# A change to a kernel

A Trainium2 kernel in Tile for eight cores. Each change is traced through the code before it is run; then its result is given, and at the end why.

## The inputs

From the reference program:

~~~python
D_MODEL = 2048
BATCH = 1
SEQ = 256
DEPTH = 1
N_MEM = 256
MLSTM_WIDTH = D_MODEL // 2
MLSTM_HEADS = 4
MLSTM_HEAD_DIM = MLSTM_WIDTH // MLSTM_HEADS
MLSTM_CHUNK = 64
CONV_WIDTH = 4
ATTN_WIDTH = D_MODEL - MLSTM_WIDTH
ATTN_HEAD_DIM = 128
ATTN_HEADS = ATTN_WIDTH // ATTN_HEAD_DIM
DILATED_PATTERNS = ((128, 1), (512, 4), (2048, 16))
ATTN_BLOCK = 128
REL_BUCKETS = 32
REL_MAX_DISTANCE = 2048
XATTN_HEADS = 4
XATTN_HEAD_DIM = D_MODEL // XATTN_HEADS
FFN_HIDDEN = -(-8 * D_MODEL // (3 * 256)) * 256
DEEPNORM_ALPHA = (2 * DEPTH) ** 0.25
DEEPNORM_BETA = (8 * DEPTH) ** -0.25
LN_EPS = 1e-5
IN_SPLITS = (MLSTM_WIDTH, MLSTM_WIDTH, MLSTM_WIDTH, MLSTM_WIDTH, MLSTM_HEADS, MLSTM_HEADS,
             ATTN_WIDTH, ATTN_WIDTH, ATTN_WIDTH)
IN_WIDTH = sum(IN_SPLITS)
kernel_name = "hymba_mlstm_dilated_attn_deepnorm"
_drawn_inputs = setup_float32
def setup_float32(seed: int = 0) -> dict:
    key = jax.random.key(0)
    ks = jax.random.split(key, 24)
    nrm = lambda k, shape, scale: jax.random.normal(k, shape, jnp.float32) * scale
    beta = DEEPNORM_BETA
    col_scales = (1.0, 1.0, beta, 1.0, 1.0, 1.0, 1.0, 1.0, beta)
    col_scale = jnp.concatenate([jnp.full((n,), s, jnp.float32) for n, s in zip(IN_SPLITS, col_scales)])
    x = nrm(ks[0], (BATCH, SEQ, D_MODEL), 1.0)
    mem = nrm(ks[1], (BATCH, N_MEM, D_MODEL), 1.0)
    w_in = nrm(ks[2], (DEPTH, D_MODEL, IN_WIDTH), D_MODEL ** -0.5) * col_scale
    forget_init = jnp.tile(jnp.linspace(3.0, 6.0, MLSTM_HEADS, dtype=jnp.float32)[None], (DEPTH, 1))
    gate_b = jnp.concatenate([nrm(ks[3], (DEPTH, MLSTM_HEADS), 0.1),
                              forget_init + nrm(ks[4], (DEPTH, MLSTM_HEADS), 0.1)], axis=-1)
    conv_w = nrm(ks[5], (DEPTH, CONV_WIDTH, 2 * MLSTM_WIDTH), CONV_WIDTH ** -0.5)
    conv_b = nrm(ks[6], (DEPTH, 2 * MLSTM_WIDTH), 0.02)
    mh_g = 1.0 + nrm(ks[7], (DEPTH, MLSTM_WIDTH), 0.02)
    rel_bias = nrm(ks[8], (REL_BUCKETS, ATTN_HEADS), 0.5)
    w_out = nrm(ks[9], (DEPTH, D_MODEL, D_MODEL), D_MODEL ** -0.5) * beta
    xq = nrm(ks[10], (DEPTH, D_MODEL, D_MODEL), D_MODEL ** -0.5)
    xk = nrm(ks[11], (DEPTH, D_MODEL, D_MODEL), D_MODEL ** -0.5)
    xv = nrm(ks[12], (DEPTH, D_MODEL, D_MODEL), D_MODEL ** -0.5) * beta
    xo = nrm(ks[13], (DEPTH, D_MODEL, D_MODEL), D_MODEL ** -0.5) * beta
    w1 = nrm(ks[14], (DEPTH, D_MODEL, FFN_HIDDEN), D_MODEL ** -0.5)
    w3 = nrm(ks[15], (DEPTH, D_MODEL, FFN_HIDDEN), D_MODEL ** -0.5)
    w2 = nrm(ks[16], (DEPTH, FFN_HIDDEN, D_MODEL), FFN_HIDDEN ** -0.5) * beta
    ln_g = 1.0 + nrm(ks[17], (DEPTH, 3, D_MODEL), 0.02)
    ln_b = nrm(ks[18], (DEPTH, 3, D_MODEL), 0.02)
    return {"x": x, "mem": mem, "w_in": w_in, "gate_b": gate_b, "conv_w": conv_w, "conv_b": conv_b,
            "mh_g": mh_g, "rel_bias": rel_bias, "w_out": w_out, "xq": xq, "xk": xk, "xv": xv,
            "xo": xo, "w1": w1, "w3": w3, "w2": w2, "ln_g": ln_g, "ln_b": ln_b}
def setup_float32(seed=0):
    import zlib
    import numpy as np
    out = dict(_drawn_inputs(seed))
    spreads = {}
    factors = {'conv_b': 8.0, 'mh_g': 8.0, 'rel_bias': 3.089}
    for name, (base, spread) in spreads.items():
        noise = np.random.default_rng([zlib.crc32(name.encode()), seed]).standard_normal(out[name].shape)
        drawn = base * np.exp(spread * noise) if base else spread * noise
        out[name] = __import__('jax').numpy.asarray(drawn.astype(out[name].dtype))
    for name, factor in factors.items():
        out[name] = (out[name] * factor).astype(out[name].dtype)
    return out
def setup_inputs():
    return {k: jnp.asarray(v).astype(jnp.bfloat16) for k, v in setup_float32(0).items()}
~~~

## The kernel

This version passes the check below. Parts that the changes do not touch are left out, as marked.

~~~python
import math
import numpy as np
import ml_dtypes
from concourse import bass, mybir
from concourse.libnrt import PhysicalAddress, get_dma_mask_from_physical, logical_to_physical_core_id
BF = mybir.dt.bfloat16
F32 = mybir.dt.float32
ALU = mybir.AluOpType
ACT = mybir.ActivationFunctionType
AX = mybir.AxisListType
ALPHA = 2.0 ** 0.25
EPS = 1e-5
GROUPS = [list(range(8))]
ALL8 = ("core_a", "core_b", "hbm")
def input_shard_spec():
    return {
        "rel_bias": (None, ALL8),
        "w_out": (None, None, ALL8),
        "xk": (None, None, ALL8),
        "xv": (None, None, ALL8),
        "xo": (None, None, ALL8),
        "w1": (None, None, ALL8),
        "w3": (None, None, ALL8),
        "w2": (None, ALL8, None),
    }
def _buckets():
    d = np.arange(256)
    f = np.maximum(d, 1).astype(np.float32)
    lb = 16 + (np.log(f / np.float32(16)) / np.float32(math.log(128.0)) * np.float32(16)).astype(np.int32)
    return np.where(d < 16, d, np.minimum(lb, 31))
def _tables():
    bk = _buckets()
    onehot = np.zeros((32, 384), np.float32)
    for k in range(383):
        delta = 255 - k
        if delta >= 0:
            onehot[bk[delta], k] = 1.0
    p = np.arange(128)[:, None]
    u = np.arange(256)[None, :]
    delta = p + 128 - u
    cnt = ((delta >= 0) & (delta <= 128)).astype(np.float32)
    cnt += (delta >= 0) & (delta % 4 == 0)
    cnt += (delta >= 0) & (delta % 16 == 0)
    maskln = np.where(cnt > 0, np.log(np.maximum(cnt, 1.0)), -30000.0).astype(np.float32)
    uu = np.arange(384)[None, :]
    tri = (p <= uu - 128).astype(np.float32)
    ident = np.eye(128, dtype=np.float32)
    anti = ident[::-1].copy()
    hi = maskln.astype(ml_dtypes.bfloat16)
    lo = (maskln - hi.astype(np.float32)).astype(ml_dtypes.bfloat16)
    bfc = np.concatenate([ident, anti, tri], axis=1).astype(ml_dtypes.bfloat16)
    return np.concatenate([hi, lo], axis=1), bfc, onehot.astype(ml_dtypes.bfloat16)
def kernel(tc, ins, outs):
    nc = tc.nc
    out = outs[0]
    pid = nc.partition_id()
    hd = pid // 2
    jj = pid % 2
    mask_np, bfc_np, onehot_np = _tables()
    mask_d = nc.inline_tensor(mask_np, name="c_mask")
    bfc_d = nc.inline_tensor(bfc_np, name="c_bf")
    onehot_d = nc.inline_tensor(onehot_np, name="c_onehot")
    wrow_d = nc.dram_tensor("wrow_scratch", [1, 384], BF)
    from contextlib import ExitStack
    with ExitStack() as es:
        sb = es.enter_context(tc.sbuf_pool(name="sb", bufs=1))
        big = es.enter_context(tc.sbuf_pool(name="big", bufs=1))
        wk = es.enter_context(tc.sbuf_pool(name="wk", bufs=2))
        pacc = es.enter_context(tc.psum_pool(name="pacc", bufs=3))
        ptp = es.enter_context(tc.psum_pool(name="ptp", bufs=2))
        pst = es.enter_context(tc.psum_pool(name="pst", bufs=2))
        pkv = es.enter_context(tc.psum_pool(name="pkv", bufs=1))
        def kvs(shape, dt=F32):
            return pkv.tile(shape, dt, name="kv", tag="kv")
        def acc(shape, dt=F32):
            return pacc.tile(shape, dt, name="acc", tag="acc")
        def tps(shape, dt=BF):
            return ptp.tile(shape, dt, name="tp", tag="tp")
        def sps(shape, dt=F32):
            return pst.tile(shape, dt, name="st", tag="st")
        kP = sb.tile([128, 2, 2, 256], BF, name="kP")
        vP = sb.tile([128, 2, 2, 256], BF, name="vP")
        bufP = [sb.tile([128, 2048], BF, name=f"bufP{H}") for H in range(2)]
        bufQ = [sb.tile([128, 2048], BF, name=f"bufQ{H}") for H in range(2)]
        bufF = sb.tile([128, 4096], BF, name="bufF")
        stB = [sb.tile([8, 256], F32, name=f"stB{H}") for H in range(2)]
        rG = sb.tile([128, 4], F32, name="rG")
        yAll = [b[:].rearrange("p (r f) -> p r f", r=8) for b in bufQ]
        x1All = [b[:].rearrange("p (r k t) -> p r k t", r=8, k=2) for b in bufP]
        x2All = x1All
        oAll = [b[:].rearrange("p (r d t) -> p r d t", r=8, d=4) for b in bufQ]
        a2a = [b[:].rearrange("p (r f) -> p r f", r=8) for b in bufQ]
        fin = [bufF[:, H * 2048:(H + 1) * 2048].rearrange("p (r f) -> p r f", r=8) for H in range(2)]
        rM = bufF[:, 0:2316]
        shared = [t[:] for t in (kP, vP, bufF, rG, *bufP, *bufQ, *stB)]
        names = ["m0", "m1", "m2", "m3", "m4", "k", "v"]
        names += [f"{n}{H}" for n in ("y", "s0", "x1", "o", "s1", "x2", "a", "f") for H in range(2)]
        cc = es.enter_context(tc.collective(replica_groups=GROUPS, shared_outs=shared, sems=len(names)))
        sem_of = dict(zip(names, cc.sems))
        def gather(key, dst, src, pattern):
            inc = cc.remote_dma_broadcast_einops(dst, src, remote_sem=sem_of[key], repeat=pattern)
            cc.wait_inc(sem_of[key], inc, acquire=[dst])
        def pair_send(key, moves, acquire, to_self=False):
            sem = sem_of[key]
            incs = set()
            for arm in tc.SwitchCoreId([mybir.EngineType.Pool], n=128):
                rank = arm.logical % 8
                inc = 0
                for to in (rank ^ 1, rank) if to_self else (rank ^ 1,):
                    phys = logical_to_physical_core_id(arm.logical - rank + to, arm.node_id_4)
                    pa = PhysicalAddress.from_phys(phys, node_id=arm.node_id_4)
                    mask = get_dma_mask_from_physical(int(arm) % 128, phys)
                    for dst, src in moves(rank % 2):
                        cc.remote_dma(dst, src, remote_sem=sem, pid=pa.pnc, routing_id=pa.rid, dma_engine_mask=mask)
                        inc += bin(mask).count("1")
                incs.add(inc)
            (inc,) = incs
            cc.wait_inc(sem, inc, acquire=acquire)
        x_d = ins["x"][0]
        mem_d = ins["mem"][0]
        wi = ins["w_in"][0]
        bfc = sb.tile([128, 640], BF, name="bfc")
        nc.scalar.dma_start(out=bfc[:], in_=bfc_d[:, :])
        onehot = sb.tile([32, 384], BF, name="onehot")
        nc.scalar.dma_start(out=onehot[:], in_=onehot_d[:, :])
        relb = sb.tile([32, 1], BF, name="relb")
        nc.scalar.dma_start(out=relb[:], in_=ins["rel_bias"][:, :])
        gb = sb.tile([1, 8], BF, name="gb")
        nc.scalar.dma_start(out=gb[:], in_=ins["gate_b"][:, :])
        ident = bfc[:, 0:128]
        anti = bfc[:, 128:256]
        trib = bfc[:, 384:512]
        xr = big.tile([128, 2, 1024], BF, name="xr", offset=28800)
        for H in range(2):
            nc.sync.dma_start(out=xr[:, H, :], in_=x_d[H * 128:(H + 1) * 128, bass.ds(jj * 1024, 1024)])
        flight = []
        depth = [4]
        def load(out, in_):
            inst = nc.sync.dma_start(out=out, in_=in_)
            inst = getattr(inst, "ins", inst)
            if len(flight) >= depth[0]:
                tc.add_manual_dep(
                    inst, flight[-depth[0]].name, mybir.DependencyInfo(mybir.DependencyClass.Sync, mybir.DependencyReason.DATA), reason="paced loads"
                )
            flight.append(inst)
        def wload(name, src, cols, n, **kw):
            chunks = src.shape[0] // 128
            t = big.tile([128, chunks, cols], BF, name=name, **kw)
            v = src.rearrange("(c p) f -> p c f", p=128)
            for i in range(n):
                sl = slice(i * chunks // n, (i + 1) * chunks // n)
                load(t[:, sl, :], v[:, sl, :])
            return t
        def half(name, col, cols, n, **kw):
            return wload(name, wi[bass.ds(jj * 1024, 1024), col if isinstance(col, slice) else bass.ds(col, cols)], cols, n, **kw)
        wkm = half("wkm", hd * 256 + 1024, 256, 2, offset=0)
        wg = half("wg", slice(4096, 4104), 8, 1, offset=28672)
        wqm = half("wqm", hd * 256, 256, 2, offset=4096)
        rows = sb.tile([15, 256], BF, name="rows")
        cw, cb = ins["conv_w"][0], ins["conv_b"]
        nc.gpsimd.dma_start(out=rows[0:4, :], in_=cw[:, bass.ds(hd * 256, 256)])
        nc.gpsimd.dma_start(out=rows[4:5, :], in_=cb[:, bass.ds(hd * 256, 256)])
        nc.gpsimd.dma_start(out=rows[5:9, :], in_=cw[:, bass.ds(hd * 256 + 1024, 256)])
        nc.gpsimd.dma_start(out=rows[9:10, :], in_=cb[:, bass.ds(hd * 256 + 1024, 256)])
        nc.gpsimd.dma_start(out=rows[10:11, :], in_=ins["mh_g"][:, bass.ds(hd * 256, 256)])
        nc.gpsimd.dma_start(out=rows[11:13, :], in_=ins["ln_g"][0, 0:2, bass.ds(pid * 256, 256)])
        nc.gpsimd.dma_start(out=rows[13:15, :], in_=ins["ln_b"][0, 0:2, bass.ds(pid * 256, 256)])
        mask = sb.tile([128, 2, 256], BF, name="mask")
        nc.gpsimd.dma_start(out=mask[:], in_=mask_d.rearrange("p (a f) -> p a f", a=2))
        wqa = half("wqa", hd * 256 + 4104, 256, 2, offset=8192)
        wka = half("wka", hd * 256 + 5128, 256, 2, offset=12288)
        wva = half("wva", hd * 256 + 6152, 256, 2, offset=16384)
        wvm = half("wvm", hd * 256 + 2048, 256, 2, offset=20480)
        wom = half("wom", hd * 256 + 3072, 256, 2, offset=24576)
        xo_r = sb.tile([128, 2, 256], BF, name="xo_r")
        nc.sync.dma_start(out=xo_r[:], in_=x_d[:, bass.ds(pid * 256, 256)].rearrange("(b p) f -> p b f", p=128))
        rows2 = sb.tile([96, 128], BF, name="rows2")
        for i, n in enumerate(("ln_g", "ln_b")):
            nc.sync.dma_start(out=rows2[i * 48:(i + 1) * 48, :], in_=ins[n][0].rearrange("l (c p) -> (l c) p", p=128))
        memr = big.tile([128, 2, 2048], BF, name="memr", offset=41216)
        memv = mem_d.rearrange("(b p) f -> p b f", p=128)
        for b in range(2):
            for q in range(2):
                load(memr[:, b, q * 1024:(q + 1) * 1024], memv[:, b, q * 1024:(q + 1) * 1024])
        wxk = wload("wxk", ins["xk"][0], 256, 4, offset=57600)
        wxv = wload("wxv", ins["xv"][0], 256, 4, offset=65792)
        wout = wload("wout", ins["w_out"][0], 256, 4, offset=73984)
        wxq = wload("wxq", ins["xq"][0][:, bass.ds(hd * 512, 512)], 512, 8, offset=82176)
        wxo = wload("wxo", ins["xo"][0], 256, 4, offset=98560)
        warm = sb.tile([128, 512], BF, name="warm")
        nc.vector.memset(warm[:], 0.0)
        ones_bf = sb.tile([128, 128], BF, name="ones_bf")
        nc.vector.memset(ones_bf[:], 1.0)
        ones_w = sb.tile([128, 256], BF, name="ones_w")
        nc.vector.memset(ones_w[:], 1.0)
        half_bf = sb.tile([1, 128], BF, name="half_bf")
        nc.vector.memset(half_bf[:], 0.5)
        inv_bf = sb.tile([128, 128], BF, name="inv_bf")
        nc.vector.memset(inv_bf[:], 1.0 / 2048.0)
        ones_f = sb.tile([128, 128], F32, name="ones_f")
        nc.vector.memset(ones_f[:], 1.0)
        inv_f = sb.tile([8, 128], F32, name="inv_f")
        nc.vector.memset(inv_f[:], 1.0 / 2048.0)
        Tf = sb.tile([128, 512], F32, name="Tf")
        nc.vector.tensor_copy(Tf[:, 0:384], bfc[:, 256:640])
        nc.vector.tensor_copy(Tf[:, 384:512], ident)
        T = Tf[:, 0:384]
        identf = Tf[:, 384:512]
        I32 = mybir.dt.int32
        def rstd(pool, dst, var):
            shp = list(var.shape)
            t = pool.tile(shp, F32, name="rs_t")
            nc.vector.tensor_scalar(dst.bitcast(I32), var.bitcast(I32), -0.5, float(0x5F3759DF), op0=ALU.mult, op1=ALU.add)
            for _ in range(2):
                nc.vector.tensor_tensor(t[:], dst, dst, op=ALU.mult)
                nc.vector.scalar_tensor_tensor(t[:], t[:], -0.5, var, op0=ALU.mult, op1=ALU.mult)
                nc.vector.scalar_tensor_tensor(dst, t[:], 1.5, dst, op0=ALU.add, op1=ALU.mult)
        def one_by(func, name, after):
            t = sb.tile([128, 1], F32, name=name)
            nc.scalar.activation(t[:], after, func, scale=0.0, bias=0.0 if func == ACT.Exp else 1.0)
            return t
        def spin(n):
            sp_ = acc([128, 512])
            for i in range(n):
                nc.tensor.matmul(sp_[:], warm[:, 0:128], warm[:], start=(i == 0), stop=(i == n - 1))
# ... lines 226 to 233 left out
        xT = big.tile([128, 8, 2, 132], BF, name="xT", offset=32896)
        nc.vector.memset(xT[:, :, 0, 0:4], 0.0)
        for H in range(2):
# ... lines 237 to 242 left out
        xW = big.tile([128, 2, 8, 2, 64], BF, name="xW", offset=37120)
# ... lines 244 to 246 left out
        sM = mx_.tile([128, 2316], BF, name="sM")
        own = mx_.tile([128, 1292], BF, name="own")
        LK, LQ, LA, LV, LVM, LO, LEND = 0, 512, 780, 1292, 1548, 2060, 2316
        OQ, OA, OV, OO = 0, 268, 780, 1036
# ... lines 251 to 255 left out
        def q_win(s):
            ps = acc([128, 2, 2, 67])
            for d in range(2):
                for c in range(8):
                    nc.tensor.matmul(
                        ps[:, d], wqm[:, c, d * 128:(d + 1) * 128], xT[:, c, :, bass.ds(place[s] * 64 + 1, 67)],
                        start=(c == 0), stop=(c == 7),
                    )
            dst = sM[:, LQ:LA] if s else own[:, OQ:OA]
            nc.scalar.copy(dst, ps[:].rearrange("p d a b -> p (d a b)"))
        q_win(1)
        gps = sps([128, 2, 2])
        gbv = gb[:].rearrange("p (a b) -> p a b", a=2)[:, :, bass.ds(hd, 1)]
        for b in range(2):
            for c in range(8):
                rhs = wg[:, c, :].rearrange("p (a b) -> p a b", a=2)[:, :, bass.ds(hd, 1)]
                nc.tensor.matmul(gps[:, b, :], xT[:, c, b, 4:132], rhs, start=(c == 0), stop=False)
            nc.tensor.matmul(gps[:, b, :], half_bf[:], gbv, start=False, stop=True)
        sG = mx_.tile([128, 4], F32, name="sG")
        nc.vector.tensor_copy(sG[:], gps[:].rearrange("p a b -> p (a b)"))
        wr_ps = sps([1, 384])
        nc.tensor.matmul(wr_ps[:], relb[:], onehot[:], start=True, stop=True)
        wr = sb.tile([1, 384], BF, name="wr")
        nc.vector.tensor_copy(wr[:], wr_ps[:])
        nc.gpsimd.dma_start(out=wrow_d[:, :], in_=wr[:])
        btr = sb.tile([128, 256], BF, name="btr")
        toep = bass.AP(tensor=wrow_d, offset=0, ap=[[1, 128], [1, 256]])
        nc.gpsimd.dma_start(out=btr[:], in_=toep)
        pair_send("m0", lambda j: [(rG[:], sG[:]), (rM[:, LK:LQ], sM[:, LK:LQ])], [rM[:, LK:LQ], rG[:]])
        cols = sb.tile([128, 2, 15], F32, name="cols")
        tp = tps([128, 2, 16])
# ... lines 287 to 289 left out
        dg = mx_.tile([128, 2, 2, 5, 128], BF, name="dg")
# ... lines 291 to 294 left out
        mhg = mx_.tile([128, 2], F32, name="mhg")
        nc.vector.tensor_scalar(mhg[:], cols[:, :, 10], 0.5, None, op0=ALU.mult)
        Town = mx_.tile([128, 2, 2, 64], F32, name="Town")
# ... lines 298 to 300 left out
        q_win(0)
        pair_send("m1", lambda j: [(rM[:, LQ:LA], sM[:, LQ:LA])], [rM[:, LQ:LA]])
        for s in (1, 0):
            ps = acc([128, 2, 2, 128])
            for i, w in enumerate((wqa, wka)):
                for c in range(8):
                    nc.tensor.matmul(
                        ps[:, i], w[:, c, bass.ds(place[s] * 128, 128)], xT[:, c, :, 4:132], start=(c == 0), stop=(c == 7)
                    )
            dst = (sM[:, LA:LV] if s else own[:, OA:OV]).rearrange("p (i t) -> p i t", i=2)
            src = ps[:].rearrange("p i a b -> p i (a b)")
            nc.scalar.activation(dst[:, 0], src[:, 0], ACT.Copy, scale=128.0 ** -0.5)
            nc.scalar.copy(dst[:, 1], src[:, 1])
        for s in (1, 0):
            ps = acc([128, 2, 128])
            for b in range(2):
                for c in range(8):
                    nc.tensor.matmul(
                        ps[:, b], xT[:, c, b, 4:132], wva[:, c, bass.ds(place[s] * 128, 128)], start=(c == 0), stop=(c == 7)
                    )
            dst = sM[:, LV:LVM] if s else own[:, OV:OO]
            nc.scalar.copy(dst, ps[:].rearrange("p a b -> p (a b)"))
        pair_send("m2", lambda j: [(rM[:, LA:LVM], sM[:, LA:LVM])], [rM[:, LA:LVM]])
        ysend = mx_.tile([128, 2, 256], BF, name="ysend")
        kmT = mx_.tile([128, 2, 256], BF, name="kmT")
        qmT = mx_.tile([128, 2, 2, 64], BF, name="qmT")
        uk = acc([128, 2, 256])
        for d in range(2):
            nc.tensor.matmul(uk[:, d], dg[:, 1, d, 4], ones_w[:], start=True, stop=False)
            for h, part in enumerate((sM, rM)):
                for t in range(4):
                    lo = LK + d * 256
                    nc.tensor.matmul(
                        uk[:, d, t:256], dg[:, 1, d, 3 - t], part[:, lo:lo + 256 - t], start=False, stop=(h == 1 and t == 3)
                    )
        th = mx_.tile([128, 2, 256], BF, name="th_k")
# ... lines 337 to 342 left out
        nc.scalar.copy(sM[:, LVM:LO], ps[:].rearrange("p a b -> p (a b)"))
        pair_send("m3", lambda j: [(rM[:, LVM:LO], sM[:, LVM:LO])], [rM[:, LVM:LO]])
        g = mx_.tile([128, 2, 2], F32, name="g")
        nc.vector.tensor_tensor(g[:].rearrange("p a b -> p (a b)"), sG[:], rG[:], op=ALU.add)
        ab = mx_.tile([128, 2], F32, name="ab")
# ... lines 348 to 350 left out
        nlf = mx_.tile([128, 2], F32, name="nlf")
        nc.vector.tensor_scalar(nlf[:], g[:, :, 1], -1.0, 0.0, op0=ALU.mult, op1=ALU.max)
        nc.vector.tensor_tensor(nlf[:], nlf[:], ab[:], op=ALU.add)
        wide = lambda col: col.broadcast_to([128, 128])
        cps = sps([128, 256])
        nc.tensor.matmul(cps[:], wide(nlf[:, 0:1]), T[:, 128:384], start=True, stop=False)
        nc.tensor.matmul(cps[:, 128:256], wide(nlf[:, 1:2]), T[:, 128:256], start=False, stop=False)
        nc.tensor.matmul(cps[:, 0:128], wide(g[:, 0, 0:1]), identf, start=False, stop=False)
        nc.tensor.matmul(cps[:, 128:256], wide(g[:, 1, 0:1]), identf, start=False, stop=True)
        def o_win(s):
            ps = acc([128, 256])
            for c in range(8):
                nc.tensor.matmul(ps[:], xW[:, s, c].rearrange("p a b -> p (a b)"), wom[:, c, :], start=(c == 0), stop=(c == 7))
            nc.scalar.copy(sM[:, LO:LEND] if s else own[:, OO:OO + 256], ps[:])
        o_win(1)
        pair_send("m4", lambda j: [(rM[:, LO:LEND], sM[:, LO:LEND])], [rM[:, LO:LEND]])
        Mb = mx_.tile([128, 256], F32, name="Mb")
        nc.vector.tensor_tensor_scan(Mb[:], cps[:], warm[:, 0:256], 0.0, op0=ALU.max, op1=ALU.max)
        negM = mx_.tile([128, 2, 64], F32, name="negM")
# ... lines 370 to 373 left out
        aps = sps([128, 4])
        nc.tensor.matmul(aps[:, 0:1], T[:, 128:256], nlf[:, 0:1], start=True, stop=True)
        nc.tensor.matmul(aps[:, 1:2], T[:, 256:384], nlf[:, 0:1], start=True, stop=False)
        nc.tensor.matmul(aps[:, 1:2], T[:, 128:256], nlf[:, 1:2], start=False, stop=True)
        for b in range(2):
            nc.tensor.matmul(aps[:, 2:3], Town[:, b].rearrange("p a b -> p (a b)"), nlf[:, b:b + 1], start=(b == 0), stop=False)
        nc.tensor.matmul(aps[:, 2:3], nmf[0:1, :], ones_f[0:1, 0:1], start=False, stop=True)
        acol = mx_.tile([128, 2], F32, name="acol")
        nc.vector.tensor_tensor(acol[:], aps[:, 0:2], g[:, :, 0], op=ALU.add)
        em = mx_.tile([128, 1], F32, name="em")
        nc.scalar.activation(em[:], aps[:, 2:3], ACT.Exp)
        D = mx_.tile([128, 192], F32, name="D")
# ... lines 386 to 392 left out
        xres = sb.tile([128, 2, 2, 128], BF, name="xres")
# ... lines 394 to 398 left out
        cols2 = sb.tile([128, 2, 3, 16], F32, name="cols2")
        gb1 = sb.tile([128, 2, 16], BF, name="gb1")
# ... lines 401 to 404 left out
        gbT = sb.tile([8, 2, 256], BF, name="gbT")
        for i, n in enumerate(("ln_g", "ln_b")):
            nc.gpsimd.dma_start(out=gbT[:, i, :], in_=ins[n][0, 2, :].rearrange("(k f) -> k f", k=8))
        sel = sb.tile([8, 128], BF, name="sel")
        nc.vector.tensor_copy(sel[:].rearrange("q (t k) -> q t k", t=16), ident[0:8, 0:8].unsqueeze(1).broadcast_to([8, 16, 8]))
        agx = sb.tile([128, 2, 2, 128], F32, name="agx")
        for k in range(2):
            nc.vector.tensor_scalar(agx[:, k], xres[:, k], cols[:, k, 11:12], ALPHA, op0=ALU.mult, op1=ALU.mult)
        uq = acc([128, 2, 2, 64])
        win = lambda t_, lo, d: t_[:, lo + d * 134:lo + d * 134 + 134].rearrange("p (a b) -> p a b", a=2)
        for d in range(2):
            nc.tensor.matmul(uq[:, d], dg[:, 0, d, 4], ones_w[:, 0:128], start=True, stop=False)
            for h, part in enumerate((win(own, OQ, d), win(rM, LQ, d))):
                for t in range(4):
                    nc.tensor.matmul(uq[:, d], dg[:, 0, d, 3 - t], part[:, :, 3 - t:67 - t], start=False, stop=(h == 1 and t == 3))
        thq = mx_.tile([128, 2, 2, 64], BF, name="th_q")
        nc.scalar.activation(thq[:], uq[:], ACT.Tanh, scale=0.5)
        nc.vector.scalar_tensor_tensor(qmT[:], thq[:], 1.0, uq[:], op0=ALU.add, op1=ALU.mult)
        qkT = mx_.tile([128, 2, 256], BF, name="qkT")
# ... lines 424 to 426 left out
        for H in range(2):
            n = 128 * (H + 1)
            off = 256 - n
            s = acc([128, 256])
            nc.tensor.matmul(s[:, 0:n], ident, mask[:, 0, off:256], start=True, stop=False)
            nc.tensor.matmul(s[:, 0:n], ident, mask[:, 1, off:256], start=False, stop=False)
            nc.tensor.matmul(s[:, 0:n], anti, btr[:, off:256], start=False, stop=False)
            nc.tensor.matmul(s[:, 0:n], qaT[:, H * 128:(H + 1) * 128], kaT[:, 0:n], start=False, stop=True)
            mx = mw.tile([128, 1], F32, name="att_mx")
            nc.vector.tensor_reduce(mx[:], s[:, 0:n], axis=AX.X, op=ALU.max, negate=True)
            pr = mw.tile([128, 256], BF, name="att_p")
            sm = mw.tile([128, 1], F32, name="att_sm")
            nc.scalar.activation(pr[:, 0:n], s[:, 0:n], ACT.Exp, bias=mx[:], accum_out=sm[:])
            rc = mw.tile([128, 1], F32, name="att_rc")
# ... lines 441 to 444 left out
        sw = mx_.tile([128, 2, 128], BF, name="sw")
# ... lines 446 to 453 left out
        memT = big.tile([128, 16, 256], BF, name="memT", offset=49408)
        def mem_t(b, gq):
            tp = tps([128, 8, 128]) if gq else kvs([128, 8, 128], BF)
            for i in range(8):
                c = gq * 8 + i
                nc.tensor.transpose(tp[:, i, :], memr[:, b, c * 128:(c + 1) * 128], ident)
            dst = memT[:, gq * 8:gq * 8 + 8, b * 128:(b + 1) * 128]
            nc.vector.tensor_copy(dst[:, 0:4], tp[:, 0:4])
            nc.scalar.copy(dst[:, 4:8], tp[:, 4:8])
        ksend = sb.tile([128, 2, 256], BF, name="ksend")
        kps = []
        def k_proj(d):
            if d == 0:
                kps.append(kvs([128, 2, 256]))
            ps = kps[0][:, d]
            for c in range(16):
                nc.tensor.matmul(ps[:], wxk[:, c, d * 128:(d + 1) * 128], memT[:, c, :], start=(c == 0), stop=(c == 15))
            if d == 1:
                nc.scalar.copy(ksend[:], kps[0][:])
        vsend = sb.tile([128, 2, 256], BF, name="vsend")
        vps = []
        def v_proj(b, lo, hi):
            if b == 0 and lo == 0:
                vps.append(kvs([128, 2, 256]))
            ps = vps[0][:, b]
            for c in range(lo, hi):
                nc.tensor.matmul(ps, memT[:, c, b * 128:(b + 1) * 128], wxv[:, c, :], start=(c == 0), stop=(c == 15))
            if hi == 16:
                nc.scalar.copy(vsend[:, b, :], ps)
        pts = []
        def attn_t(H):
            pr = probs[H]
            tp = tps([128, 2, 128])
            for b in range(H + 1):
                nc.tensor.transpose(tp[:, b, :], pr[:, b * 128:(b + 1) * 128], ident)
            pT = mw.tile([128, 2, 128], BF, name="att_pT")
            nc.vector.tensor_copy(pT[:, 0:H + 1, :], tp[:, 0:H + 1, :])
            pts.append(pT)
        def attn_mm(H):
            pT = pts[H]
            yps = acc([128, 128])
            for b in range(H + 1):
                for h, (part, lo) in enumerate(((own, OV), (rM, LV))):
                    nc.tensor.matmul(
                        yps[:], part[:, lo + b * 128:lo + b * 128 + 128], pT[:, b, :], start=(b == 0 and h == 0), stop=(b == H and h == 1)
                    )
            nc.scalar.copy(ysend[:, H, 0:128], yps[:])
        mem_t(0, 0)
        ops_ = acc([128, 256])
        nc.tensor.matmul(ops_[:], ident, own[:, OO:OO + 256], start=True, stop=False)
        nc.tensor.matmul(ops_[:], ident, rM[:, LO:LEND], start=False, stop=True)
        tho = mx_.tile([128, 256], BF, name="tho")
        nc.scalar.activation(tho[:], ops_[:], ACT.Tanh, scale=0.5)
# ... lines 507 to 511 left out
        for b in range(2):
            for h, part in enumerate((sM, rM)):
                lo = LVM + b * 256
                nc.tensor.matmul(nps[:, 0:256], sw[:, b, :], part[:, lo:lo + 256], start=(b == 0 and h == 0), stop=(b == 1 and h == 1))
        dn = mx_.tile([128, 4], F32, name="dn")
        nc.vector.scalar_tensor_tensor(dn[:, 0:1], nps[:, 256:257], -1.0, em[:], op0=ALU.mult, op1=ALU.max)
        nc.vector.tensor_tensor(dn[:, 0:1], dn[:, 0:1], nps[:, 256:257], op=ALU.max)
        nc.vector.scalar_tensor_tensor(dn[:, 1:2], dn[:, 0:1], EPS, dn[:, 0:1], op0=ALU.mult, op1=ALU.mult)
        bst = mx_.tile([128, 6], F32, name="bst")
        nc.vector.bn_stats(bst[:], nps[:, 0:256])
        mv = mx_.tile([128, 2], F32, name="mv")
# ... lines 523 to 526 left out
        ym = mx_.tile([128, 256], BF, name="ym")
        nc.vector.scalar_tensor_tensor(ym[:], nps[:, 0:256], mv[:, 0:1], tho[:], op0=ALU.subtract, op1=ALU.mult)
        one_x = one_by(ACT.Exp, "one_x", dn[:, 3:4])
        dsc = mx_.tile([128, 128], BF, name="dsc")
# ... lines 531 to 539 left out
        for e in range(2):
            nc.tensor.matmul(tp[:, e, :, :].rearrange("p a b -> p (a b)"), ym[:, e * 128:(e + 1) * 128], dsc[:], start=True, stop=True)
        for e in range(2):
            nc.vector.tensor_scalar(ysend[:, :, 128 + e * 64:192 + e * 64], tp[:, e, :, :], mhg[:, e:e + 1], None, op0=ALU.mult)
        for H in range(2):
            gather(f"y{H}", yAll[H], ysend[:, H, :], "R p f -> S p R f")
        mxs.close()
        lt = es.enter_context(tc.sbuf_pool(name="lt", bufs=2, reuse_waits="tile"))
        k_proj(0)
        depth[0] = 3
        w1 = wload("w1t", ins["w1"][0], 704, 16, offset=0)
        w3 = wload("w3t", ins["w3"][0], 704, 16, offset=22528)
        one = [{}, {}]
        def stats_of(H, resid, ps):
            xp = wk.tile([128, 2, 2, 128], BF, name="xp")
            nc.vector.scalar_tensor_tensor(xp[:, 0], resid, ALPHA, ps[:], op0=ALU.mult, op1=ALU.add)
            nc.scalar.activation(xp[:, 1], xp[:, 0], ACT.Square)
            one[H]["xp"] = xp
        def send_stats(l, H):
            xp = one[H]["xp"]
            sp_ = sps([1, 2, 128])
            for k in range(2):
                nc.tensor.matmul(sp_[:], ones_bf[:, 0:1], xp[:, :, k, :], start=(k == 0), stop=(k == 1))
            st = wk.tile([1, 256], F32, name="st_send")
            nc.scalar.copy(st[:], sp_[:].rearrange("p a b -> p (a b)"))
            gather(f"s{l}{H}", stB[H][:], st[:], "R p f -> S (R p) f")
        def send_x(H):
            gather(f"x1{H}", x1All[H], one[H]["xg"][:], "R p a f -> S p R a f")
        def w_out(H, between=None):
            ps = acc([128, 2, 128])
            y = yAll[H]
            for k in range(2):
                i = 0
                for r in range(8):
                    nc.tensor.matmul(ps[:, k, :], wout[:, 8 + r, k * 128:(k + 1) * 128], y[:, r, 0:128], start=(i == 0), stop=False)
                    i += 1
                for h in range(4):
                    for e in range(2):
                        nc.tensor.matmul(
                            ps[:, k, :], wout[:, h * 2 + e, k * 128:(k + 1) * 128],
                            y[:, 2 * h:2 * h + 2, 128 + e * 64:192 + e * 64], start=False, stop=(i == 15),
                        )
                        i += 1
                if between and k == 0:
                    between()
            xg = wk.tile([128, 2, 128], BF, name="xg")
            for k in range(2):
                nc.vector.scalar_tensor_tensor(xg[:, k], ps[:, k], cols[:, k, 11:12], agx[:, k, H], op0=ALU.mult, op1=ALU.add)
            one[H]["xg"] = xg
            if H == 0:
                send_x(0)
            stats_of(H, xres[:, :, H, :], ps)
        def row_stats(H):
            mine = lt.tile([8, 2, 2, 64], F32, name="st_own")
            cst = sps([128, 2, 2])
            sv = stB[H][:].rearrange("p (i t) -> p i t", i=2)[:, :, bass.ds(jj * 64, 64)]
            nc.vector.tensor_copy(mine[:], sv.unsqueeze(2).broadcast_to([8, 2, 2, 64]))
            for i in range(2):
                nc.tensor.matmul(cst[:, i, 0:1], stB[H][:, i * 128:i * 128 + 128], inv_f[:, 0:1], start=True, stop=True)
            for i in range(2):
                nc.tensor.matmul(cst[:, i, 1:2], mine[:, i].rearrange("p a b -> p (a b)"), inv_f[:, 0:1], start=True, stop=True)
            cs = lt.tile([128, 5, 2], F32, name="cs")
            m, w, hw, r, nsd = (cs[:, q] for q in range(5))
            nc.vector.tensor_copy(cs[:, 0:2], cst[:])
            nc.vector.tensor_tensor(nsd, m, m, op=ALU.mult)
            nc.vector.tensor_tensor(w, nsd, w, op=ALU.subtract)
            nc.vector.tensor_scalar(w, w, 0.0, EPS, op0=ALU.min, op1=ALU.subtract)
            nc.vector.tensor_scalar(r.bitcast(I32), w.bitcast(I32), -0.5, float(0x1F3759DF), op0=ALU.mult, op1=ALU.add)
            nc.vector.tensor_scalar(hw, w, 0.5, None, op0=ALU.mult)
            for _ in range(2):
                nc.vector.tensor_tensor(nsd, r, r, op=ALU.mult)
                nc.vector.tensor_tensor(nsd, nsd, hw, op=ALU.mult)
                nc.vector.scalar_tensor_tensor(r, nsd, 1.5, r, op0=ALU.add, op1=ALU.mult)
            nc.vector.tensor_tensor(nsd, w, r, op=ALU.mult)
            one[H]["cs"] = cs
        def bias(H):
            cs = one[H]["cs"]
            bs = lt.tile([64, 256], F32, name="x_b")
            nc.vector.tensor_scalar(bs[:], gk[0:64, 0, :], cs[0:64, 0, 1:2], None, op0=ALU.mult)
            nc.vector.scalar_tensor_tensor(bs[:], gk[0:64, 1, :], cs[0:64, 4, 1:2], bs[:], op0=ALU.mult, op1=ALU.add)
            one[H]["bs"] = bs
        def q_proj(H, ds_):
            x1 = x1All[H]
            if 0 in ds_:
                one[H]["qp"] = acc([128, 4, 64])
            qp = one[H]["qp"]
            for d in ds_:
                for c in range(16):
                    nc.tensor.matmul(
                        qp[:, d, :], wxq[:, c, d * 128:(d + 1) * 128], x1[:, c // 2, c % 2, bass.ds(jj * 64, 64)],
                        start=(c == 0), stop=(c == 15),
                    )
            if 3 in ds_:
                qT = lt.tile([128, 4, 64], BF, name="xqT")
                nc.scalar.activation(qT[:], qp[:], ACT.Copy, scale=512.0 ** -0.5)
                one[H]["qT"] = qT
        def scores(H):
            qT, cs = one[H]["qT"], one[H]["cs"]
            sp_ = acc([64, 256])
            for d in range(4):
                nc.tensor.matmul(sp_[:], qT[:, d, :], kP[:, d // 2, d % 2, :], start=(d == 0), stop=(d == 3))
            s_ = lt.tile([64, 256], F32, name="x_s")
            nc.vector.tensor_tensor(s_[:], sp_[:], one[H]["bs"][:], op=ALU.subtract)
            mx = lt.tile([64, 1], F32, name="x_mx")
            nc.vector.tensor_reduce(mx[:], s_[:], axis=AX.X, op=ALU.max, negate=True)
            nc.vector.tensor_tensor(mx[:], mx[:], cs[0:64, 3, 1:2], op=ALU.mult)
            pr = lt.tile([64, 256], BF, name="x_p")
            sm = lt.tile([64, 1], F32, name="x_sm")
            nc.scalar.activation(pr[:], s_[:], ACT.Exp, bias=mx[:], scale=cs[0:64, 3, 1:2], accum_out=sm[:])
            rc = lt.tile([64, 1], F32, name="x_rc")
            nc.vector.reciprocal(rc[:], sm[:])
            dr = lt.tile([64, 64], BF, name="x_dr")
            nc.vector.tensor_scalar(dr[:], ident[0:64, 0:64], rc[:], one_x[0:64, :], op0=ALU.mult, op1=ALU.mult)
            one[H]["pr"], one[H]["dr"] = pr, dr
        def attend(H):
            pr = one[H]["pr"]
            tp = tps([128, 2, 64], F32)
            for b in range(2):
                nc.tensor.matmul(tp[:, b, :], pr[:, b * 128:(b + 1) * 128], one[H]["dr"][:], start=True, stop=True)
            pT = lt.tile([128, 2, 64], BF, name="x_pT")
            nc.vector.tensor_copy(pT[:], tp[:])
            one[H]["pT"] = pT
        def attend_v(H):
# ... lines 663 to 670 left out
            os_ = lt.tile([128, 4, 64], BF, name="osend")
            nc.scalar.copy(os_[:], op_[:])
            one[H]["osend"] = os_
            gather(f"o{H}", oAll[H], os_[:], "R p a f -> S p R a f")
        def local_norm(H):
            cs, xp = one[H]["cs"], one[H]["xp"]
            dd = lt.tile([128, 2, 128], F32, name="dd")
            nc.vector.tensor_scalar(dd[:, 0], identf, cs[:, 3, 0:1], None, op0=ALU.mult)
            nc.vector.tensor_scalar(dd[:, 1], dd[:, 0], cs[:, 0, 0:1], None, op0=ALU.mult)
            mp = tps([128, 2, 128], F32)
            nc.tensor.matmul(mp[:], ones_f[:], dd[:], start=True, stop=True)
            t = lt.tile([128, 2, 128], F32, name="xn1")
            nc.vector.tensor_tensor(t[:], xp[:, 0], mp[:, 0:1, :].broadcast_to([128, 2, 128]), op=ALU.mult)
            nc.vector.tensor_tensor(t[:], t[:], mp[:, 1:2, :].broadcast_to([128, 2, 128]), op=ALU.subtract)
            xs = sb.tile([128, 2, 128], BF, name=f"xs0{H}")
            for k in range(2):
                nc.scalar.activation(xs[:, k, :], t[:, k, :], ACT.Identity, scale=cols[:, k, 11:12], bias=cols[:, k, 13:14])
            one[H]["xs"] = xs
        def x_o(H):
            o = oAll[H]
            ps = acc([128, 2, 128])
            for k in range(2):
                i = 0
                for h in range(4):
                    for d in range(4):
                        nc.tensor.matmul(
                            ps[:, k, :], wxo[:, h * 4 + d, k * 128:(k + 1) * 128], o[:, 2 * h:2 * h + 2, d, :],
                            start=(i == 0), stop=(i == 15),
                        )
                        i += 1
            stats_of(H, one[H]["xs"][:], ps)
        def norm_apply(H):
            xp = one[H]["xp"]
            mp = kvs([128, 2, 128])
            nc.tensor.matmul(mp[:], inv_f[:], stB[H][:], start=True, stop=True)
            var = wk.tile([128, 128], F32, name="var")
            nc.scalar.activation(var[:], mp[:, 0, :], ACT.Square)
            t = wk.tile([128, 2, 128], F32, name="xn")
            nc.vector.tensor_tensor(t[:], xp[:, 0], mp[:, 0:1, :].broadcast_to([128, 2, 128]), op=ALU.subtract)
            nc.vector.tensor_tensor(var[:], mp[:, 1, :], var[:], op=ALU.subtract)
            nc.vector.tensor_scalar(var[:], var[:], 0.0, EPS, op0=ALU.max, op1=ALU.add)
            nc.vector.reciprocal(var[:], var[:])
            rs = wk.tile([128, 128], F32, name="rs")
            nc.scalar.activation(rs[:], var[:], ACT.Sqrt)
            xs = sb.tile([128, 2, 128], BF, name=f"xs1{H}")
            for k in range(2):
                nc.vector.tensor_tensor(t[:, k], t[:, k], rs[:], op=ALU.mult)
                if k == 0:
                    nc.scalar.activation(xs[:, k, :], t[:, k, :], ACT.Identity, scale=cols[:, k, 12:13], bias=cols[:, k, 14:15])
                else:
                    nc.vector.tensor_scalar(xs[:, k, :], t[:, k, :], cols[:, k, 12:13], cols[:, k, 14:15], op0=ALU.mult, op1=ALU.add)
            one[H]["xs1"] = xs
            gather(f"x2{H}", x2All[H], xs[:], "R p a f -> S p R a f")
        def stage_ffn(H, between=None):
            x2 = x2All[H]
            hT = lt.tile([128, 6, 128], BF, name="hT")
            for t0 in (0, 2, 4):
                ps = acc([128, 2, 2, 128])
                for t in (t0, t0 + 1):
                    if between:
                        between(t)
                    lo = min(t * 128, 576)
                    for wi_, w in ((0, w1), (1, w3)):
                        for c in range(16):
                            nc.tensor.matmul(
                                ps[:, wi_, t - t0, :], w[:, c, lo:lo + 128], x2[:, c // 2, c % 2, :],
                                start=(c == 0), stop=(c == 15),
                            )
                th = lt.tile([128, 2, 128], BF, name="f_th")
                nc.scalar.activation(th[:], ps[:, 0], ACT.Tanh, scale=0.5)
                gg = lt.tile([128, 2, 128], F32, name="f_g")
                nc.vector.scalar_tensor_tensor(gg[:], th[:], one_f[0][:], ps[:, 0], op0=ALU.add, op1=ALU.mult)
                nc.vector.scalar_tensor_tensor(hT[:, t0:t0 + 2, :], gg[:], 0.5, ps[:, 1], op0=ALU.mult, op1=ALU.mult)
            if between:
                between(6)
            nc.vector.memset(hT[0:64, 5, :], 0.0)
            part = lt.tile([128, 8, 16, 16], BF, name="part")
            for q in range(4):
                ps = acc([128, 4, 128])
                for t in range(4):
                    for kc in range(6):
                        nc.tensor.matmul(
                            ps[:, t, :], w2[:, kc, (q * 4 + t) * 128:(q * 4 + t + 1) * 128], hT[:, kc, :],
                            start=(kc == 0), stop=(kc == 5),
                        )
                dst = part[:, :, q * 4:(q + 1) * 4, :].rearrange("p s c t -> p c s t")
                src = ps[:].rearrange("p c (s t) -> p c s t", s=8)
                nc.vector.tensor_copy(dst[:, 0:2], src[:, 0:2])
                nc.scalar.copy(dst[:, 2:4], src[:, 2:4])
            s = sem_of[f"a{H}"]
            inc = cc.remote_dma_broadcast_einops(
                a2a[H], part[:].rearrange("p s c t -> p s (c t)"), remote_sem=s, rearrange="R p S f -> S p R f"
            )
            cc.wait_inc(s, inc, acquire=[a2a[H]])
        def stage_out(H):
            ps = kvs([128, 256])
            for r in range(8):
                nc.tensor.matmul(ps[:], ident, a2a[H][:, r, :], start=(r == 0), stop=(r == 7))
            z = lt.tile([128, 2, 16, 16], BF, name="z")
            x2v = x2All[H].rearrange("p r k t -> p (r k) t")[:, :, bass.ds(pid * 16, 16)]
            psv = ps[:].rearrange("p (c t) -> p c t", c=16)
            sp_ = sps([128, 2, 16])
            for h in range(2):
                cs_ = slice(h * 8, (h + 1) * 8)
                nc.vector.scalar_tensor_tensor(z[:, 0, cs_], x2v[:, cs_], ALPHA, psv[:, cs_], op0=ALU.mult, op1=ALU.add)
                nc.scalar.activation(z[:, 1, cs_], z[:, 0, cs_], ACT.Square)
                for c in range(h * 8, (h + 1) * 8):
                    nc.tensor.matmul(sp_[:], inv_bf[:], z[:, :, c, :], start=(c == 0), stop=(c == 15))
            zg = lt.tile([128, 16, 16], F32, name="z_t")
            nc.vector.tensor_tensor(zg[:], z[:, 0], cols2[:, 0, 2, :].unsqueeze(2).broadcast_to([128, 16, 16]), op=ALU.mult)
            ms = lt.tile([128, 2, 16], F32, name="z_ms")
            nc.vector.tensor_copy(ms[:], sp_[:])
            var = lt.tile([128, 16], F32, name="z_var")
            nc.vector.tensor_tensor(var[:], ms[:, 0, :], ms[:, 0, :], op=ALU.mult)
            nc.vector.tensor_tensor(var[:], ms[:, 1, :], var[:], op=ALU.subtract)
            nc.vector.tensor_scalar(var[:], var[:], 0.0, EPS, op0=ALU.max, op1=ALU.add)
            rs = lt.tile([128, 16], F32, name="z_rs")
            nc.vector.reciprocal(var[:], var[:])
            nc.scalar.activation(rs[:], var[:], ACT.Sqrt)
            zo_ = lt.tile([128, 2, 16, 8], BF, name="z_o")
            nc.vector.tensor_tensor(
                zo_[:].rearrange("p i t k -> p k i t"),
                zg[:].rearrange("p (k i) t -> p k i t", i=2),
                rs[:].unsqueeze(1).unsqueeze(1).broadcast_to([128, 8, 2, 16]), op=ALU.mult
            )
            mrs = lt.tile([8, 16], F32, name="z_mrs")
            nc.vector.scalar_tensor_tensor(mrs[:], ms[0:8, 0, :], -1.0, rs[0:8, :], op0=ALU.mult, op1=ALU.mult)
            smr = lt.tile([8, 16, 8], BF, name="z_smr")
            nc.vector.tensor_tensor(
                smr[:], sel[:].rearrange("q (t k) -> q t k", t=16), mrs[:].unsqueeze(2).broadcast_to([8, 16, 8]), op=ALU.mult
            )
            tp = tps([128, 2, 128], F32)
            for i in range(2):
                nc.tensor.matmul(tp[:, i, :], zo_[:, i].rearrange("p t k -> p (t k)"), ident, start=True, stop=False)
                nc.tensor.matmul(tp[:, i, :], sel[:], gbT[:, 1, i * 128:(i + 1) * 128], start=False, stop=False)
                nc.tensor.matmul(
                    tp[:, i, :], smr[:].rearrange("q t k -> q (t k)"), gbT[:, 0, i * 128:(i + 1) * 128], start=False, stop=True
                )
            fs = lt.tile([128, 256], BF, name="fs")
            nc.scalar.copy(fs[:], tp[:].rearrange("p a b -> p (a b)"))
            gather(f"f{H}", fin[H], fs[:], "R p f -> S p R f")
            dst = out[0, H * 128:(H + 1) * 128, :].flatten().rearrange("(s p f) -> p s f", s=8, f=256)
            nc.sync.dma_start(out=dst, in_=fin[H])
        k_proj(1)
        pair_send("k", lambda j: [(kP[:, j], ksend[:])], [kP[:]], to_self=True)
        order.close()
        order.enter_context(tc.manual_schedule(engines={mybir.EngineType.PE, mybir.EngineType.DVE, mybir.EngineType.Activation}))
        w_out(0)
        gwp = tps([128, 4, 2], F32)
        for d in range(4):
            for c in range(16):
                nc.tensor.matmul(gwp[:, d], wxq[:, c, d * 128:(d + 1) * 128], gb1[:, :, c], start=(c == 0), stop=(c == 15))
        gwq = sb.tile([128, 4, 2], BF, name="gwq")
        nc.scalar.copy(gwq[:], gwp[:])
        spin(2)
        send_stats(0, 0)
        gkp = kvs([128, 2, 256])
        for i in range(2):
            for d in range(4):
                nc.tensor.matmul(
                    gkp[:, i], gwq[:, d, i:i + 1].broadcast_to([128, 128]), kP[:, d // 2, d % 2, :], start=(d == 0), stop=(d == 3)
                )
        gk = sb.tile([128, 2, 256], F32, name="gk")
        nc.scalar.activation(gk[:], gkp[:], ACT.Copy, scale=512.0 ** -0.5)
        v_proj(0, 0, 8)
        q_proj(0, (0, 1, 2, 3))
        row_stats(0)
        bias(0)
        v_proj(0, 8, 16)
        scores(0)
        v_proj(1, 0, 16)
        pair_send("v", lambda j: [(vP[:, j], vsend[:])], [vP[:]], to_self=True)
        w2 = big.tile([128, 6, 2048], BF, name="w2t", offset=45056)
        for i in range(5):
            for q in range(2):
                sl = slice(q * 1024, (q + 1) * 1024)
                load(w2[:, i, sl], ins["w2"][0][i * 128:(i + 1) * 128, sl])
        for q in range(2):
            load(w2[:, 5, q * 1024:(q + 1) * 1024], ins["w2"][0][576:704, q * 1024:(q + 1) * 1024])
        w_out(1)
        attend(0)
        spin(4)
        attend_v(0)
        send_x(1)
        local_norm(0)
        send_stats(0, 1)
        q_proj(1, (0, 1))
        x_o(0)
        q_proj(1, (2, 3))
        send_stats(1, 0)
        row_stats(1)
        norm_apply(0)
        one_f = [one_by(ACT.Exp, "one_f", one[0]["xs1"][:, 0, 0:1])]
        bias(1)
        scores(1)
        spin(20)
        def hook(t):
            if t == 1:
                attend(1)
            elif t == 2:
                attend_v(1)
            elif t == 3:
                local_norm(1)
            elif t == 4:
                x_o(1)
            elif t == 5:
                send_stats(1, 1)
            elif t == 6:
                norm_apply(1)
                order.close()
                one_f[0] = one_by(ACT.Exp, "one_f2", one[1]["xs1"][:, 0, 0:1])
        stage_ffn(0, hook)
        stage_out(0)
        stage_ffn(1)
        stage_out(1)
~~~

## The check

Each version is built for the chip and then run in the instruction-level simulator with its race detector on. The run must end, and the outputs must be finite and agree with the reference within bounds. A version can fail by a data race, a semaphore race, a deadlock, NaN or inf, wrong values, a read of memory that it has not written, or a refusal by the build. The simulator fills memory that was never written with NaN and refuses most reads of bytes that still belong to an earlier tile. Tile gives a tile its slot at its first write; tiles of one tag take their slots in the order in which the code first writes them, while other ready work may be reordered; a deadlock over slots is found when the kernel is built.

## Change 1, to the kernel above

~~~diff
--- before.py
+++ after.py
@@ -93,7 +93,7 @@
         fin = [bufF[:, H * 2048:(H + 1) * 2048].rearrange("p (r f) -> p r f", r=8) for H in range(2)]
         rM = bufF[:, 0:2316]
         shared = [t[:] for t in (kP, vP, bufF, rG, *bufP, *bufQ, *stB)]
-        names = ["m0", "m1", "m2", "m3", "m4", "k", "v"]
+        names = ["g0", "g1", "m0", "m1", "m2", "m3", "m4", "k", "v"]
         names += [f"{n}{H}" for n in ("y", "s0", "x1", "o", "s1", "x2", "a", "f") for H in range(2)]
         cc = es.enter_context(tc.collective(replica_groups=GROUPS, shared_outs=shared, sems=len(names)))
         sem_of = dict(zip(names, cc.sems))
@@ -808,11 +808,10 @@
                 )
             fs = lt.tile([128, 256], BF, name="fs")
             nc.scalar.copy(fs[:], tp[:].rearrange("p a b -> p (a b)"))
-            gather(f"f{H}", fin[H], fs[:], "R p f -> S p R f")
             dst = out[0, H * 128:(H + 1) * 128, :].flatten().rearrange("(s p f) -> p s f", s=8, f=256)
-            nc.sync.dma_start(out=dst, in_=fin[H])
-        k_proj(1)
-        pair_send("k", lambda j: [(kP[:, j], ksend[:])], [kP[:]], to_self=True)
+            for key, lo, hi in ((f"f{H}", 0, 64), (f"g{H}", 64, 128)):
+                gather(key, fin[H][lo:hi], fs[lo:hi, :], "R p f -> S p R f")
+                nc.sync.dma_start(out=dst[lo:hi], in_=fin[H][lo:hi])
         order.close()
         order.enter_context(tc.manual_schedule(engines={mybir.EngineType.PE, mybir.EngineType.DVE, mybir.EngineType.Activation}))
         w_out(0)
@@ -854,16 +853,17 @@
         send_x(1)
         local_norm(0)
         send_stats(0, 1)
+        spin(6)
+        x_o(0)
         q_proj(1, (0, 1))
-        x_o(0)
+        send_stats(1, 0)
         q_proj(1, (2, 3))
-        send_stats(1, 0)
         row_stats(1)
         norm_apply(0)
         one_f = [one_by(ACT.Exp, "one_f", one[0]["xs1"][:, 0, 0:1])]
         bias(1)
         scores(1)
-        spin(20)
+        spin(12)
         def hook(t):
             if t == 1:
                 attend(1)
~~~

### Trace

1. Diff inventory.
- Hunk 1: `names` gains "g0" and "g1", so `sems=len(names)` rises from 23 to 25.
- Hunk 2, first part: in `stage_out`, one `gather` of `fin[H]` and one store become a loop over partitions 0:64 (key f) and 64:128 (key g), each with its own store.
- Hunk 2, second part: `k_proj(1)` and `pair_send("k", ...)` go. This touches the kv bank, `ksend`, `kP` and semaphore "k".
- Hunk 3: `spin(6)` is added, `x_o(0)` moves ahead of `q_proj(1, (0, 1))`, `send_stats(1, 0)` moves ahead of `q_proj(1, (2, 3))`, and `spin(20)` becomes `spin(12)`.

2. Semaphore count. Printed before: 7 names plus 8 × 2 = 23. After: 25. Two more are small against the 256 on the core, of which some are reserved. `dict(zip(names, cc.sems))` pairs each key with its own semaphore; `f0`, `g0`, `f1` and `g1` are each used in one gather and one wait. No two streams share a count, which closes this place.

3. Split final gather. For H=0, trip 1 sends `fs[0:64, :]` into `fin[0][0:64]`, shape [64, 8, 256], waits on f0 with `acquire=[dst]`, then stores `dst[0:64]`. Trip 2 does the same for 64:128 on g0. `dst` is a "p s f" view, so slicing dim 0 takes matching rows. The last trip, H=1 on g1, covers `fin[1][64:128]`. Is any row left unsent? 0:64 and 64:128 cover all 128 rows. Both halves of `fs` come from the one `nc.scalar.copy(fs[:], ...)`. Starts at partitions 0 and 64 stay within dim 0.

4. Removed block: what waits and writes go with it? `k_proj(0)` still runs: it opens `kps.append(kvs([128, 2, 256]))` and puts 16 matmuls into `kps[0][:, 0]`. The evacuation stands under `if d == 1:` as `nc.scalar.copy(ksend[:], kps[0][:])`, reached only by the removed call. So `ksend` gets no write from the printed code, and the second half of the bank gets none.

5. Who then writes `kP`? It is declared `kP = sb.tile([128, 2, 2, 256], BF, name="kP")` and listed in `shared`. Its only printed writer was the removed `pair_send("k", lambda j: [(kP[:, j], ksend[:])], [kP[:]], to_self=True)`, which filled j=0 and j=1 from the pair's two cores and acquired `kP[:]`. The "v" send writes `vP` only. Listing a tile as a shared output puts no bytes in it, and no memset names it. The left-out regions precede `k_proj(0)` or lie inside `attend_v`; no printed line shows a replacement send, and the printed original had its sole "k" send here.

6. First read. After `order.close()` come `w_out(0)`, the `gwp` matmuls, `gwq`, `spin(2)` and `send_stats(0, 0)`. Then `gkp` takes `kP[:, d // 2, d % 2, :]` as moving operand: first trip i=0, d=0 reads `kP[:, 0, 0, :]`; a middle trip i=0, d=3 reads `kP[:, 1, 1, :]`; the last i=1, d=3 reads it again. All four [128, 256] blocks are unwritten bytes on all eight cores. The wait on "k" is gone too, so nothing blocks the read. `scores(0)` and `scores(1)` read the same blocks later.

7. Would the run stop for a slot first? The kv tag has one buffer. `kps[0]` has as its accessors the 16 matmuls of d=0; with those done it can be released to `gkp` at its first write. No cycle appears.

8. Reordered tail. `x_o(0)` takes an acc slot, and `stats_of` takes a third `xp` with bufs=2; the tile from `w_out(0)` was last read in `local_norm(0)`, which is earlier in the code. `qp` of H=1 then spans `send_stats(1, 0)`, which uses tag st rather than acc. The s10 send into `stB[0]` follows the arrival of o0 from every core, and each core sent o0 after its `row_stats(0)` matmuls and copy fed `scores(0)`. Nothing found.

9. `spin(6)` and `spin(12)` each write one acc tile from `warm`, start at i=0 and stop at the last. Their contents are not read.

10. Weighing. The split gather and the reorder hold. The lost K exchange is certain on every schedule: `gkp` would meet never-written `kP`, NaN-filled in the simulator, before any output exists. NaN downstream and, less likely, a build complaint about a tile with no writer are second readings of the same fault. The forecast is a read of unwritten memory.

Verdict before the run: it reads memory that it has not written, or goes out of bounds (chance of passing: 3 in 100).

### Result

The version read memory that it had not written, or went out of bounds.

~~~text
concourse.bass_interp.WorkerFailure: Worker process crashed during simulation: 1 (exit code 1), 2 (exit code 1), 3 (exit code 1), 4 (exit code 1), 5 (exit code 1), 6 (exit code 1), 7 (exit code 1), 8 (exit code 1)
Worker 1 raised RuntimeError: Attempt to read data for sbuf tensor kP_122 (id: 6) accessed memory that's uninitialized
(The other workers' errors are in this exception's `raised`, and on stderr.)
~~~

## Trying a fix

Steps 4 to 6 found this fault. The message's `kP_122` is the tile `kP`, whose only printed writer was the removed `pair_send("k", ...)`; workers 1 to 8 all crashed, and the printed error is Worker 1's. A repair has to supply `k_proj(1)` as well, since `ksend` is copied only under `if d == 1:`.

~~~diff
--- before.py
+++ after.py
@@ -813,4 +813,6 @@
                 gather(key, fin[H][lo:hi], fs[lo:hi, :], "R p f -> S p R f")
                 nc.sync.dma_start(out=dst[lo:hi], in_=fin[H][lo:hi])
+        k_proj(1)
+        pair_send("k", lambda j: [(kP[:, j], ksend[:])], [kP[:]], to_self=True)
         order.close()
         order.enter_context(tc.manual_schedule(engines={mybir.EngineType.PE, mybir.EngineType.DVE, mybir.EngineType.Activation}))
~~~

Both `kP[:, 0]` and `kP[:, 1]` are again filled before `gkp` reads them, and key "k" still has its semaphore. The split final gather and the reordered tail stay. What the first fault may have hidden is there: a remote write of s10 into `stB[0]`, ordered by the o0 exchange after the readers of s00, or the two half gathers racing over `fin`, on disjoint partitions. The total of 25 semaphores might also exceed what the collective grants. Chance of passing: 77 in 100.

The patched version passed the check.

The run confirms that the two restored lines cure the fault. They take back the removal of the K exchange and keep the rest of change 1: the two half gathers with their own stores, 25 semaphores and the reordered tail all passed together. Neither a race over `fin` or `stB[0]` nor a shortage of semaphores appeared. The printed code shows no other place to mend. The patched version was not run on a chip.

## Why change 1 failed

The rule, that most reads need an earlier write of the same bytes, comes from the check's terms and the message; the absence of the writer comes from the code. Before the change, the send filled both halves of the tile, and its `acquire=[kP[:]]` made the later reads wait for the announced count. The message names no instruction, so `gkp` is only the likely reader. A chip would be harmed (not run): cross-attention keys would be whatever SBUF held.

The trace in hindsight. The forecast was right. Steps 4 to 6 decided it. The counts hold: 7 + 16 = 23, 25 after, 16 matmuls in `k_proj(0)`, four blocks of `kP`.

Step 8 holds as far as the code is printed: `xp` is taken first in `w_out(0)`, second in `w_out(1)` and third in `x_o(0)`, after `local_norm(0)` has read the first. Its link from the o0 that a core sends back to `scores(0)` rests on `attend_v`, partly left out.

The result settles step 10's doubt between an unwritten read, NaN and a build complaint. It bears out step 7, since a deadlock over slots is found when the kernel is built and this version reached the simulator. The first run could not test steps 3 and 8 to the end; the patched version, which keeps the split gather and the third hunk of change 1, bears both out.

To carry over. When a change removes a send or a projection beside the lines it means to rewrite, list each buffer those lines alone filled, here `kP` and `ksend`, and look for a later read of it.
